# A change to a kernel

A Trainium2 kernel in Tile. Each change is traced through the code before it is run; then its result is given, and at the end why.

## The inputs

From the reference program:

~~~python
D_MODEL = 1024
BATCH = 1
SEQ = 512
DEPTH = 2
CHUNK = 64
N_MIXERS = 2
N_CONV_LAYERS = (DEPTH + 1) // 2
N_SSD_LAYERS = DEPTH // 2
N_MOD = 6
EPS = 1e-6
SC_WIDTH = 3
M_EXPAND = 2
M_D_INNER = M_EXPAND * D_MODEL
M_HEAD_DIM = 64
M_N_HEADS = M_D_INNER // M_HEAD_DIM
M_N_GROUPS = 8
M_HEADS_PER_GROUP = M_N_HEADS // M_N_GROUPS
M_D_STATE = 128
M_CONV_WIDTH = 4
M_CONV_DIM = M_D_INNER + 2 * M_N_GROUPS * M_D_STATE
M_IN_DIM = M_D_INNER + M_CONV_DIM + M_N_HEADS
SSD_CHUNK = CHUNK
D_FF = -(-8 * D_MODEL // (3 * 256)) * 256
kernel_name = "hybrid_shortconv_ssd_streaming_trunk"
_drawn_inputs = setup_inputs
def setup_inputs(seed: int = 0) -> dict:
    key = jax.random.key(seed)
    ks = jax.random.split(key, 20)
    f32 = jnp.float32
    nrm = lambda k, shape, scale: jax.random.normal(k, shape, f32) * scale
    dt_init = jnp.exp(jax.random.uniform(ks[11], (N_SSD_LAYERS, M_N_HEADS), f32,
                                         np.log(1e-3), np.log(1e-1)))
    return {
        "x": nrm(ks[0], (BATCH, SEQ, D_MODEL), 1.0),
        "c": nrm(ks[1], (BATCH, D_MODEL), 1.0),
        "ada_w": nrm(ks[2], (D_MODEL, DEPTH * N_MOD * D_MODEL), 0.5 * D_MODEL ** -0.5),
        "ada_b": nrm(ks[3], (DEPTH * N_MOD * D_MODEL,), 0.02),
        "norm_g": 1.0 + nrm(ks[4], (DEPTH, 4, D_MODEL), 0.02),
        "a_w_in": nrm(ks[5], (N_CONV_LAYERS, D_MODEL, 3 * D_MODEL), D_MODEL ** -0.5),
        "a_conv_w": nrm(ks[6], (N_CONV_LAYERS, SC_WIDTH, D_MODEL), SC_WIDTH ** -0.5),
        "a_w_out": nrm(ks[7], (N_CONV_LAYERS, D_MODEL, D_MODEL), D_MODEL ** -0.5),
        "m_w_in": nrm(ks[8], (N_SSD_LAYERS, D_MODEL, M_IN_DIM), D_MODEL ** -0.5),
        "m_conv_w": nrm(ks[9], (N_SSD_LAYERS, M_CONV_WIDTH, M_CONV_DIM), M_CONV_WIDTH ** -0.5),
        "m_conv_b": nrm(ks[10], (N_SSD_LAYERS, M_CONV_DIM), 0.02),
        "m_dt_bias": dt_init + jnp.log(-jnp.expm1(-dt_init)),
        "m_a_log": jnp.log(jax.random.uniform(ks[12], (N_SSD_LAYERS, M_N_HEADS), f32, 1.0, 16.0)),
        "m_d": 1.0 + nrm(ks[13], (N_SSD_LAYERS, M_N_HEADS), 0.1),
        "m_norm_g": 1.0 + nrm(ks[14], (N_SSD_LAYERS, M_D_INNER), 0.02),
        "m_w_out": nrm(ks[15], (N_SSD_LAYERS, M_D_INNER, D_MODEL), M_D_INNER ** -0.5),
        "f_w_in": nrm(ks[16], (DEPTH, D_MODEL, 2 * D_FF), D_MODEL ** -0.5),
        "f_w_out": nrm(ks[17], (DEPTH, D_FF, D_MODEL), D_FF ** -0.5),
    }
def setup_inputs(seed=0):
    import zlib
    import numpy as np
    out = dict(_drawn_inputs(seed))
    spreads = {}
    factors = {'norm_g': 2.715, 'm_conv_b': 8.0, 'm_d': 28.264, 'm_norm_g': 42.831}
    for name, (base, spread) in spreads.items():
        noise = np.random.default_rng([zlib.crc32(name.encode()), seed]).standard_normal(out[name].shape)
        drawn = base * np.exp(spread * noise) if base else spread * noise
        out[name] = __import__('jax').numpy.asarray(drawn.astype(out[name].dtype))
    for name, factor in factors.items():
        out[name] = (out[name] * factor).astype(out[name].dtype)
    return out
~~~

## The kernel

This version passes the check below. Parts that the changes do not touch are left out, as marked.

~~~python
from contextlib import ExitStack
import concourse.bass as bass
import concourse.tile as tile
from concourse import mybir
from concourse.masks import make_identity, make_upper_triangular
from concourse._compat import with_exitstack
F32 = mybir.dt.float32
F32R = mybir.dt.float32r
AF = mybir.ActivationFunctionType
ALU = mybir.AluOpType
AX = mybir.AxisListType
PSUM = bass.MemoryType.PSUM
DRAM = bass.MemoryType.DRAM
P = 128
T = 512
# ... lines 16 to 18 left out
NF = DFF // P
# ... lines 20 to 26 left out
HALVES = (slice(0, 256), slice(256, 512))
FULL = slice(0, 512)
MUL, ADD, SUB = ALU.mult, ALU.add, ALU.subtract
# ... lines 30 to 36 left out
):
# ... lines 38 to 45 left out
    wst_p = ctx.enter_context(tc.tile_pool(name="wst", bufs=2))
# ... lines 47 to 105 left out
    def ada_fold(acc, dst):
        dve.tensor_reduce(dst, acc.rearrange("p (b r) -> p b r", r=32), axis=AX.X, op=ADD, apply_transpose=True)
    def ada_fin(col0, part, bank=aux_ps):
# ... lines 109 to 112 left out
        for b in range(4):
            r = slice(b * 32, (b + 1) * 32)
# ... lines 115 to 120 left out
        elif kind == 2:
# ... lines 122 to 127 left out
    def ada_stage(j0, n, stage):
        res = []
        for b in range(2):
            c0 = b * D + j0 * P
            parts = []
            for q in range(n):
                st = stage()
                rows = slice(q * D // n, (q + 1) * D // n)
                dma(st, ada_w[rows, c0:c0 + n * P].rearrange("(k p) f -> p k f", p=P))
                parts.append(st)
            res.append(parts)
# ... lines 139 to 165 left out
    def split_w(src, dst, nk):
        act.copy(dst[:, 0, :nk, :], src)
        dve.tensor_tensor(dst[:, 1, :nk, :], src, dst[:, 0, :nk, :].bitcast(F32), SUB)
    def load_w(srcs, nk=KD, k0=0, later=None):
# ... lines 170 to 175 left out
        for b in range(o // P):
# ... lines 177 to 180 left out
            else:
                later.append((lambda sw=sw, w=w: act.copy(w[:, 0, :nk, :], sw),
                              lambda sw=sw, w=w: dve.tensor_tensor(w[:, 1, :nk, :], sw,
                                                                   w[:, 0, :nk, :].bitcast(F32), SUB)))
            res.append(w)
        return res
    def load_wo(m, hf, k0, nk, later=None, stage=None):
        src = m[k0 * P:(k0 + nk) * P, hf * T:(hf + 1) * T].rearrange("(k p) f -> p k f", p=P)
        if stage is None:
            st = wst_p.tile([P, 4, T], F32, tag="wst", name="wsto")
            dma(st[:, :nk, :], src)
        res = []
        for k in range(0, nk, 2):
# ... lines 194 to 196 left out
            else:
                sk = stage()
                dma(sk, src[:, k:k + 2, :])
            if later is None:
                split_w(sk, w, 2)
            else:
                later.append(lambda sk=sk, w=w: split_w(sk, w, 2))
            res += [(k0 + k, w, 0), (k0 + k + 1, w, 1)]
        return res
    def load_lead(srcs, tile4, later=None):
# ... lines 207 to 215 left out
        for b in range(o // P):
            parts = [tile4([P, 2, 4, P], F32R, "whl4") for _ in range(2)]
            for i, w in enumerate(parts):
                def op(w=w, src=st[:, 4 * i:4 * i + 4, b * P:(b + 1) * P]):
                    split_w(src, w, 4)
                if later is None:
                    op()
                else:
                    later.append(op)
            res.append(parts)
# ... lines 226 to 228 left out
    def mm3(dst, w, kk, a, sl, start, stop):
        pe.matmul(dst, w_at(w, 0, kk), a[:, 0, sl], start=start, stop=False)
        pe.matmul(dst, w_at(w, 0, kk), a[:, 1, sl], start=False, stop=False)
        pe.matmul(dst, w_at(w, 1, kk), a[:, 0, sl], start=False, stop=stop)
# ... lines 233 to 263 left out
    def make_h(s, j, hj, src, sl):
# ... lines 265 to 267 left out
        def value():
            us.append(t2("u")[:, :n])
            dve.tensor_scalar(us[0], src, acol[:, s * 8 + j:s * 8 + j + 1], mods[:, q:q + 1], MUL, ADD)
        return (value, lambda: act.activation(hj[:, 0, sl], src, AF.Identity, bias=mods[:, q:q + 1],
                                       scale=acol[:, s * 8 + j:s * 8 + j + 1]),
                lambda: dve.tensor_tensor(hj[:, 1, sl], us[0], hj[:, 0, sl].bitcast(F32), SUB))
# ... lines 274 to 291 left out
""".split()
    LATE = 3
    def out_begin(s, w, get_act, K, gg, xn_tile, first, lead, after, stage=None):
        ys = [None, None]
        mk = (mm_ps, aux_ps) if first == "mm" else (aux_ps, mm_ps)
        def mm_tiles(hf, ks, tiles, get=get_act):
            for k, wt, kk in ks:
                a = get(k)
                for t in tiles:
                    tk = slice(t * P, (t + 1) * P)
# ... lines 302 to 320 left out
        class Boundary:
# ... lines 322 to 329 left out
            def cols(self, hf):
                return slice(hf * T, (hf + 1) * T)
# ... lines 332 to 349 left out
            def rt1(self, _, t):
                st = self.st[t]
                st["s1"] = small(1)
                act.activation(st["s1"], st["s2"][:, 1:2], AF.Sqrt, bias=st["b1"], scale=1.0 / D)
            def rc1(self, _, t):
                dve.reciprocal(self.st[t]["s1"], self.st[t]["s1"])
            def x(self, hf, t):
                c = self.cols(hf)
                dve.scalar_tensor_tensor(xt[t][:, c], self.yg[hf, t], self.st[t]["s1"], xt[t][:, c], MUL, ADD)
                if s == 3:
                    dma(out[0, t * P:(t + 1) * P, c], xt[t][:, c])
            def x_end(self):
                for q, put in zip(HALVES, (dma_s, dma)):
                    c = slice(T + q.start, T + q.stop)
                    dve.scalar_tensor_tensor(xt[3][:, c], self.yg[1, 3][:, q], self.st[3]["s1"], xt[3][:, c], MUL, ADD)
                    put(out[0, 3 * P:, c], xt[3][:, c])
            def xs(self, hf, t):
# ... lines 367 to 369 left out
                src, ss = xt[t][:, self.cols(hf)], st["s4"][:, hf:hf + 1]
                if (hf, t) == (1, 3):
                    dve.scalar_tensor_tensor(self.xn[t][hf], src, 1.0, src, MUL, MUL, accum_out=ss)
                else:
                    act.activation(self.xn[t][hf], src, AF.Square, accum_out=ss)
# ... lines 375 to 384 left out
            def xn_(self, hf, t):
                dst, src, r = self.xn[t][hf], xt[t][:, self.cols(hf)], self.st[t]["s3"]
                if hf == 0:
                    act.activation(dst, src, AF.Copy, scale=r)
                else:
                    dve.tensor_scalar(dst, src, r, None, MUL)
# ... lines 391 to 397 left out
            def u_(self, hi, j):
                u = self.u[hi, j] = tmp.tile([P, 256], F32, tag="uh", name="u", bufs=2)
                src = self.pt[hi, j // 2][:, j % 2 * 256:(j % 2 + 1) * 256]
                o = (s + 1) * 8 + j
                a, b = acol[:, o:o + 1], mods[:, (s + 1) * 24 + j:(s + 1) * 24 + j + 1]
                if j // 2 % 2 == 1:
                    dve.tensor_scalar(u, src, a, b, MUL, ADD)
                else:
                    act.activation(u, src, AF.Identity, bias=b, scale=a)
            def hi(self, hi, j):
                act.copy(self.h[j][:, 0, HALVES[hi]], self.u[hi, j])
            def lo(self, hi, j):
                sl = HALVES[hi]
                dve.tensor_tensor(self.h[j][:, 1, sl], self.u[hi, j], self.h[j][:, 0, sl].bitcast(F32), SUB)
# ... lines 412 to 420 left out
            def rest(self, i):
                for kk in range(2, KD):
                    mm3(self.acc[i][:, HALVES[1]], self.ws[i], kk, self.h[kk], HALVES[1], False, kk == KD - 1)
# ... lines 424 to 429 left out
        def finish(tail=None, ws=None):
# ... lines 431 to 443 left out
            return bd.h, [bd.acc[i] for i in range(6)], bd.rest, more
# ... lines 445 to 457 left out
    with ExitStack() as ph:
        ada_p.append(ph.enter_context(tc.tile_pool(name="adap", bufs=3, reuse_waits="tile")))
# ... lines 460 to 485 left out
        def lead_load(kp, step=2):
            st = lead_src[kp] = wst_p.tile([P, 2, 768], F32, tag="wst", name="wst_l")
            for k in range(0, 2, step):
                yield
                for i, c0 in enumerate((D, 2 * D, 0)):
# ... lines 491 to 498 left out
        def lead_split(kp, ks, q, part):
            w, src = lead[kp][q], lead_src[kp][:, ks, (slice(0, T), slice(T, 768))[q]]
            if part == 0:
                act.copy(w[:, 0, ks, :], src)
            else:
                dve.tensor_tensor(w[:, 1, ks, :], src, w[:, 0, ks, :].bitcast(F32), SUB)
# ... lines 505 to 533 left out
        def busy(dst, n):
            for _ in range(n):
                pe.matmul(dst, ident, ident, start=True, stop=True)
# ... lines 537 to 543 left out
        with tc.manual_schedule(engines={PE_ENGINE, mybir.EngineType.SP, mybir.EngineType.Activation,
# ... lines 545 to 566 left out
            rows_stat(0, slice(0, D), dve, ss[:, 0:1])
# ... lines 568 to 570 left out
            rows_scale(0, slice(0, D), dve)
# ... lines 572 to 574 left out
            rows_stat(1, slice(0, D), act, ss[:, 1:2])
            rows_root(1, ss[:, 1:2])
            rows_recip(1)
            rows_scale(1, slice(0, D), act)
# ... lines 579 to 582 left out
            rows_stat(2, slice(0, D), dve, ss[:, 2:3])
            rows_root(2, ss[:, 2:3])
            s2, b1 = small(2), small(1)
            rows_stat(3, slice(0, T), dve, s2[:, 0:1])
            rows_stat(3, slice(T, D), act, s2[:, 1:2])
            dve.tensor_scalar(b1, s2[:, 0:1], 1.0 / D, EPS, MUL, ADD)
            rows_recip(2)
            rows_scale(2, slice(0, D), dve)
# ... lines 591 to 598 left out
            rows_scale(3, slice(0, T), dve)
            rows_scale(3, slice(T, D), act)
            for j in range(KD - 1):
                turn(3, j)
            lead_ps = [None] * 6
            hdo = {}
            def acc_of(i):
                if lead_ps[i] is None:
                    lead_ps[i] = (aux_ps if i < 2 else mm_ps)("li")
                return lead_ps[i]
# ... lines 609 to 614 left out
            def step(name):
# ... lines 616 to 618 left out
                elif name == "q7":
                    xtr.append(aux_ps("xtr"))
# ... lines 621 to 624 left out
                elif kind == "A":
# ... lines 626 to 634 left out
                elif kind in "ETR":
                    next(mods_[int(i)])
                elif kind in "uHl":
# ... lines 638 to 640 left out
                    hdo[j]["uHl".index(kind)]()
                elif kind == "w":
# ... lines 643 to 645 left out
                    lead_split(kk // 2, slice(kk % 2, kk % 2 + 1) if kk < 2 else slice(0, 2),
                               "lb".index(name[2]), "cs".index(name[1]))
# ... lines 648 to 650 left out
                elif name[:2] == "k0" and name[2] in "abc":
                    kmm(0, int(name[3]), ("abc".index(name[2]),))
# ... lines 653 to 661 left out
            def ada_begin(n):
                quarters.extend((c0, kh) for c0 in ada_sets[:n] for kh in range(4))
                del ada_sets[:n]
# ... lines 665 to 669 left out
            def ada_load():
                if quarters:
# ... lines 672 to 674 left out
                    ada_st.append((c0, kh, st))
            def ada_steps():
                n = 0
                while ada_st:
# ... lines 679 to 683 left out
                    for k in range(2):
                        ada_madd(acc, st[:, k, :], kh * 2 + k)
                        if k:
                            ada_load()
                            if kh == 3:
                                ada_fold(acc, part[:, n % 2 * 16:n % 2 * 16 + 16])
                                if n % 2:
                                    fins.append(ada_fin(c0 - 512, part, mm_ps if len(fins) == 2 else aux_ps))
# ... lines 692 to 715 left out
            def gate_b(j, psb):
# ... lines 717 to 719 left out
                acts.append(a)
                return lambda: dve.tensor_tensor(a[:, 1, :], u, a[:, 0, :].bitcast(F32), SUB)
# ... lines 722 to 726 left out
            gate_c(0, lead_ps[0])
            split(0)
            gate_c(1, lead_ps[1])
            gate_v(0, lead_ps[2])
            split(1)
            gate_v(1, lead_ps[3])
            taps(0)
            lows = [gate_b(0, lead_ps[4])]
            taps(1)
            lows.append(gate_b(1, lead_ps[5]))
# ... lines 737 to 739 left out
            for k in range(18):
# ... lines 741 to 743 left out
                elif k == 14:
                    ops = next(parts[0])
                    splits += [(op,) for op in ops]
                tiles.append(in_chunk(ws[k], h))
                if i == 0 and k:
                    lows.append(gate_b(jp - 1, tiles[k - 1]))
                elif i in (1, 2):
                    gate_c(jp + i - 1, tiles[k - 1])
                elif i in (3, 4):
                    gate_v(jp + i - 3, tiles[k - 1])
                    taps(jp + i - 3)
                elif i == 5:
                    lows.append(gate_b(jp, tiles[k - 1]))
# ... lines 757 to 773 left out
                if k == 13:
                    ggs.append(make_gg(0, gg_tile))
# ... lines 776 to 789 left out
            tail.append(load_wo(w_out0, 1, KD - 4, 4, todo[4], ada_tile))
# ... lines 791 to 798 left out
        h, lead_ps, rest, more = begun
# ... lines 800 to 802 left out
        def gate(f, pst):
            gates[f] = t2("g")
            act.activation(gates[f], pst, AF.Silu)
        def up(f, pst):
            g, a = gates[f], act_tile(f"ff{f}")
            dve.tensor_mul(g, pst, g)
            act.copy(a[:, 0, :], g)
            acts.append(a)
            lows.append(lambda: dve.tensor_tensor(a[:, 1, :], g, a[:, 0, :].bitcast(F32), SUB))
# ... lines 812 to 820 left out
        def sums(n):
            for _ in range(n):
                have = len(fins)
                next(madds, None)
                if len(fins) > have:
                    todo.append(ada_end(have))
        with tc.manual_schedule(engines={PE_ENGINE, mybir.EngineType.SP, mybir.EngineType.Activation,
# ... lines 828 to 830 left out
            for i, f in ((0, 0), (2, 0), (1, 1), (3, 1), (4, 2), (5, 3)):
                rest(i)
                if i in (2, 3):
                    up(f, lead_ps[i])
                    sums(1)
                    low_parts()
                else:
                    gate(f, lead_ps[i])
# ... lines 839 to 842 left out
            for k in range(2 * NF - 6):
                if k % 2 == 0 and k < 2 * NF - 10:
                    load_pair(k // 2 + 1)
                elif k == 2 * NF - 10:
                    ops = next(parts[0])
                    splits += [(op,) for op in ops]
                tiles.append(in_chunk(ws[k], h))
# ... lines 850 to 852 left out
                if j < 2 and k > 2:
                    gate(4 + 2 * q + j, tiles[k - 1])
                elif k:
                    up(2 + 2 * q + j, tiles[k - 1])
# ... lines 857 to 860 left out
                if k == 2 * NF - 12:
                    ggs.append(make_gg(1, gg_tile))
            up(NF - 1, tiles[-1])
# ... lines 864 to 872 left out
        h, lead_ps, rest, wz1 = begun
        assert not ada_sets and not quarters
    with ExitStack() as ph:
# ... lines 876 to 893 left out
        def dt_steps(raw):
# ... lines 895 to 926 left out
            dve.tensor_tensor(z, pc[:, P:2 * P], cs2, SUB)
# ... lines 928 to 948 left out
        def conv4(pst, cidx, dst):
# ... lines 950 to 956 left out
            act.activation(dst, u, AF.Silu)
# ... lines 958 to 960 left out
        class Group:
# ... lines 962 to 970 left out
            def weights(self, i):
# ... lines 972 to 974 left out
                elif i == 1:
# ... lines 976 to 979 left out
            def conv(self, i, pst):
                g = self.g
                dst, c = ((self.xs[0], 2 * g), (self.xs[1], 2 * g + 1), (self.bt, 16 + g), (self.ct, 24 + g))[i]
                return conv4(pst, c, dst)
# ... lines 984 to 991 left out
            def step_a(self):
# ... lines 993 to 1017 left out
                for cc in range(NCH):
                    sl = slice(cc * P, (cc + 1) * P)
# ... lines 1020 to 1027 left out
            def states(self):
# ... lines 1029 to 1036 left out
                for cc, src in ((1, ps01[:, 1, :]), (2, ps2[:, 0, :])):
                    dve.tensor_tensor(hv(prev[:, cc, :]), hv(prev[:, cc - 1, :]),
                                      dec[:, 4 * g:4 * g + 4, cc].unsqueeze(2).to_broadcast([P, 4, HD]), MUL)
                    dve.tensor_add(prev[:, cc, :], prev[:, cc, :], src)
            def e_sub(self, q):
                e = self.e[:, 2 * q:2 * q + 2]
                for hh in range(2):
                    for cc in range(NCH):
                        sl = slice(cc * P, (cc + 1) * P)
                        hd = 4 * self.g + 2 * q + hh
                        dve.tensor_scalar(e[:, hh, sl], e[:, hh, sl], cs_tok[:, hd, cc:cc + 1], 0.0,
                                          SUB, ALU.min)
# ... lines 1049 to 1057 left out
            def step_c(self, q):
                g = self.g
                pyo = aux_ps("yo")
                for cc in range(1, NCH):
                    sl = slice(cc * P, (cc + 1) * P)
# ... lines 1063 to 1065 left out
                for cc in range(NCH):
                    sl = slice(cc * P, (cc + 1) * P)
# ... lines 1068 to 1087 left out
                ygs.append(y0)
            def split_sq(self):
# ... lines 1090 to 1092 left out
                dve.tensor_tensor(lo, self.accg, hi.bitcast(F32), SUB)
# ... lines 1094 to 1111 left out
        def y_act(k):
# ... lines 1113 to 1116 left out
            dve.tensor_tensor(a[:, 1, :], ygs[k], a[:, 0, :].bitcast(F32), SUB)
# ... lines 1118 to 1127 left out
        with tc.manual_schedule(engines={PE_ENGINE, mybir.EngineType.Activation, mybir.EngineType.DVE}):
            cur, nxt, nn = Group(0), Group(1), Group(2)
            nxt.weights(0)
            convs = [cur.conv(i, lead_ps[1 + i]) for i in range(4)]
            rest(0)
            raw = dt_raw(lead_ps[0])
            rest(1)
# ... lines 1135 to 1139 left out
            rest(2)
# ... lines 1141 to 1144 left out
            rest(3)
            next(convs[2])
            rest(4)
            next(convs[3])
            rest(5)
# ... lines 1150 to 1161 left out
            cur.project_z(0, lead_ps[5])
# ... lines 1163 to 1167 left out
            for i in range(2):
                conv2.append(nxt.project(i))
# ... lines 1170 to 1178 left out
            conv2.append(nxt.project(2))
# ... lines 1180 to 1189 left out
            conv2.append(nxt.project(3))
# ... lines 1191 to 1206 left out
            for g in range(1, NG - 1):
# ... lines 1208 to 1231 left out
                conv2.append(nxt.project(2))
# ... lines 1233 to 1237 left out
                conv2.append(nxt.project(3))
# ... lines 1239 to 1267 left out
            ops = next(parts[0])
            for op in ops[:3]:
                op()
            cur.step_a()
            for op in ops[3:]:
                op()
            next(parts[0])
            for q in range(2):
                cur.e_mul(q)
            for op in next(parts[0]):
                op()
            cur.states()
            next(parts[0])
            for op in next(parts[0]):
                op()
            ops = next(parts[1])
            for op in ops[:5]:
                op()
            cur.step_cc()
            next(parts[0])
            cur.sums()
            cur.root()
            cur.norm()
        for op in ops[5:]:
            op()
        with tc.manual_schedule(engines={PE_ENGINE}):
            next(parts[1])
            core.close()
            bp.append(ph.enter_context(tc.tile_pool(name="bp", bufs=13, reuse_waits="tile")))
            gg2.append(make_gg(2, lambda: tile4b([P, D], F32, "gg")))
            begun = out_finish(parts)
    PRODUCTS = (("A", "b11", "a11"), ("B", "b21", "a12"), ("C", "b22", "a12"), ("A", "b22", "a11"),
                ("D", "b12", "s1"), ("A", "b11", "a21"), ("A", "b21", "a22"))
    with ExitStack() as ph:
        fo = ph.enter_context(tc.tile_pool(name="fo", bufs=3, reuse_waits="tile"))
        fb = ph.enter_context(tc.tile_pool(name="fb", bufs=1, reuse_waits="tile"))
        h, lead_ps, rest, more = begun
        w1, w2 = f_w_in[1], f_w_out[1]
        NP = NF // 2
        gates = {}
        tq = [fb.tile([P, 2, 2, 4, 256], F32R, tag=f"w2t{i}", name=f"tq{i}") for i in range(2)]
        sums_w = fb.tile([P, 2, 2, 4, P], F32, tag="w2t2", name="sg")
        raw = fb.tile([P, NF, T], F32, tag="raw", name="raw")
        s1t = fb.tile([P, NP, 256], F32, tag="s1t", name="s1t")
        units = [(0, 1), (2, 3)] + [(p,) for p in range(4, NP)]
        unit_of = {p: i for i, u in enumerate(units) for p in u}
        rows_of = {}
        def w2_rows(p, n=1):
            return w2[2 * p * P:(2 * p + 2 * n) * P, :].rearrange("(i c p) f -> p i c f", p=P, c=2)
        def w2_tile(i):
            n = len(units[i])
            if i < 3:
                t = fb.tile([P, n, 2, D], F32, tag=f"w2t{i}", name=f"w2t{i}")
            else:
                t = wst_p.tile([P, 1, 2, D], F32, tag="wst", name="w2s")
            rows_of[i] = (t[:, :, 0, :], t[:, :, 1, :])
        def w2_load(i, *names):
            u = units[i]
            for name in names:
                r, c = int(name[1]) - 1, int(name[2]) - 1
                dma(b_(i, name), w2_rows(u[0], len(u))[:, :, r, c * T:(c + 1) * T])
        def b_(i, name, q=None):
            t = rows_of[i][int(name[1]) - 1][:, :, slice(0, T) if name[2] == "1" else slice(T, D)]
            return t if q is None else t[:, q, :]
        def a_(name, p, n=1):
            if name == "s1":
                return s1t[:, p:p + n, :]
            c = int(name[2]) - 1
            v = raw[:, 2 * p:2 * (p + n), :].rearrange("p (i c) t -> p i c t", c=2)
            return v[:, :, c, slice(0, 256) if name[1] == "1" else slice(256, T)]
# ... lines 1338 to 1351 stand in the diff
        UN = 16
        LO, HI = HALVES
        FACTORS = {"P1": ("X", 0, "A"), "P2": ("X", 4, "B"), "P3": ("S", 0, "C"), "P4": ("Z", 4, "A"),
                   "P5": ("Y", 0, "C"), "P6": ("Y", 4, "A"), "P7": ("Z", 0, "A")}
        staged, wts, banks, outs = {}, {}, {}, {}
        def w1_cols(u, f, kh=None):
            c0 = u % 2 * DFF + (4 + u // 2 * 2 + f) * P
            rows = slice(0, D) if kh is None else slice(kh * T, (kh + 1) * T)
            return w1[rows, c0:c0 + P].rearrange("(k p) f -> p k f", p=P)
        def add_(dst, src):
            pool.dma_start(dst, src, accum_op=ADD)
        def fetch(u):
            st, sg = wst_p.tile([P, 16, P], F32, tag="wst", name="wsu"), sums_w[:, u % 2]
            staged[u] = st, sg
            if u < UN:
                dma(sg[:, 0], w1_cols(u, 1, 0))
                dma(sg[:, 1], w1_cols(u, 1, 1))
            if u:
                dma(st[:, 8:12, :], w1_cols(u - 1, 1, 0))
            dma(st[:, 0:8, :], w1_cols(u, 0))
            if u:
                dma(st[:, 12:16, :], w1_cols(u - 1, 1, 1))
            if u < UN:
                add_(flat2(sg[:, 0]), flat2(sg[:, 1]))
            if u:
                add_(flat2(st[:, 8:12, :]), flat2(staged[u - 1][0][:, 0:4, :]))
        def flat2(ap):
            return ap.rearrange("p k f -> p (k f)")
        def split(dst, src):
            act.copy(dst[:, 0], src)
            dve.tensor_tensor(dst[:, 1], src, dst[:, 0].bitcast(F32), SUB)
        def whole():
            return whl_p.tile([P, 2, 8, P], F32R, tag="whl", name="whl")
        def split_x(u):
            wts["X", u] = whole()
            split(wts["X", u], staged[u][0][:, 0:8, :])
        def split_y(u):
            wts["Y", u] = whole()
            split(wts["Y", u], staged[u][1].rearrange("p s k f -> p (s k) f"))
        def split_z(u):
            wts["Z", u] = whole()
            split(wts["Z", u], staged[u + 1][0][:, 8:16, :])
        def split_s(u):
            wts["S", u] = fo.tile([P, 2, 4, P], F32R, tag="ao", name="wss")
            split(wts["S", u], staged[u][0][:, 4:8, :])
        def sum_y(u):
            st, sg = staged[u]
            dve.tensor_add(sg[:, 1], sg[:, 0], st[:, 0:4, :])
        def sum_s(u):
            st, sg = staged[u]
            dve.tensor_add(st[:, 4:8, :], sg[:, 1], st[:, 4:8, :])
        def moving(q, k, hl):
            if q in ("P1", "P2"):
                return h[k + (4 if q == "P2" else 0)][:, hl, LO]
            if q == "P3":
                return h[4 + k][:, hl, HI]
            i = ("P5", "P6", "P7", "P4").index(q)
            return tq[i // 2][:, i % 2, hl, k, :]
        def product(u, q):
            kind, k0, r = FACTORS[q]
            if q in ("P1", "P5", "P2"):
                banks[r, u] = (aux_ps if r == "B" else mm_ps)(f"s{r}")
            dst, w = banks[r, u][:, LO], wts[kind, u]
            for k in range(4):
                for i, (wl, al) in enumerate(((0, 0), (0, 1), (1, 0))):
                    pe.matmul(dst, w[:, wl, k0 + k, :], moving(q, k, al), skip_group_check=True,
                              start=q in ("P1", "P5", "P2") and k == 0 and i == 0, stop=k == 3 and i == 2)
        def out_of(u, f):
            if (u, f) not in outs:
                outs[u, f] = raw[:, 4 + u // 2 * 2 + f, :] if u % 2 else t2("g")
            return outs[u, f]
        def keep(u, r, f, part):
            act.copy(out_of(u, f)[:, part], banks[r, u][:, LO])
        def c11(u):
            dve.tensor_add(out_of(u, 0)[:, LO], banks["B", u][:, LO], out_of(u, 0)[:, LO])
        def c12(u):
            o, f = out_of(u, 0), 4 + u // 2 * 2
            dve.tensor_add(o[:, HI], banks["C", u][:, LO], o[:, HI])
            if u % 2:
                dve.tensor_mul(o, o, gates[f])
            else:
                gates[f] = o
                act.activation(o, o, AF.Silu)
        def c22(u):
            o = out_of(u, 1)
            dve.scalar_tensor_tensor(o[:, HI], banks["A", u][:, LO], -1.0, o[:, HI], MUL, SUB)
            if u % 2 == 0:
                act.activation(o[:, HI], o[:, HI], AF.Silu)
        def c21(u):
            o, f = out_of(u, 1), 5 + u // 2 * 2
            act.activation(o[:, LO], banks["A", u][:, LO], AF.Copy if u % 2 else AF.Silu, scale=-1.0)
            if u % 2:
                dve.tensor_mul(o, o, gates[f])
                raw_done(f)
            else:
                gates[f] = o
        even = list(range(NP))
        odd = [4, 0, 1, 2, 3] + list(range(5, NP))
        steps = [(i, p) for i in range(7) for p in (odd if i % 2 else even)]
        NT = (len(steps) + 1) // 2
        w_of, a_of = {}, {}
        def w_prep(n):
            w = whl_p.tile([P, 2, 2, T], F32R, tag="whl", name="whlo")
            part = steps[2 * n:2 * n + 2]
            us = {unit_of[p] for _, p in part}
            if len(us) == 1 and len(part) == 2:
                todo = [(slice(0, 2), b_(us.pop(), PRODUCTS[part[0][0]][1]))]
            else:
                todo = [(slice(q, q + 1), b_(unit_of[p], PRODUCTS[i][1])[:, units[unit_of[p]].index(p):][:, :1])
                        for q, (i, p) in enumerate(part)]
            for sl, srcw in todo:
                act.copy(w[:, 0, sl, :], srcw)
                dve.tensor_tensor(w[:, 1, sl, :], srcw, w[:, 0, sl, :].bitcast(F32), SUB)
            w_of[n] = w
        def a_prep(n):
            a = fo.tile([P, 2, 2, 256], F32R, tag="ao", name="ao")
            part = steps[2 * n:2 * n + 2]
            if len(part) == 2 and part[0][0] == part[1][0] and part[1][1] == part[0][1] + 1:
                todo = [(slice(0, 2), part[0], 2)]
            else:
                todo = [(slice(q, q + 1), st, 1) for q, st in enumerate(part)]
            for sl, (i, p), m in todo:
                srca = a_(PRODUCTS[i][2], p, m)
                act.copy(a[:, 0, sl, :], srca)
                dve.tensor_tensor(a[:, 1, sl, :], srca, a[:, 0, sl, :].bitcast(F32), SUB)
            for _, (i, p), m in todo:
                if i == 0:
                    dve.tensor_tensor(a_("a11", p, m), a_("s1", p, m), a_("a11", p, m), SUB)
                elif i == 1:
                    dve.tensor_add(a_("a12", p, m), a_("a12", p, m), a_("a11", p, m))
            a_of[n] = a
        bank = {}
        def products(tiles):
            for sub in range(2):
                for n in tiles:
                    for q, (i, p) in enumerate(steps[2 * n:2 * n + 2]):
                        r = PRODUCTS[i][0]
                        if r not in bank:
                            bank[r] = [(mm_ps if r == "C" else aux_ps)(f"c{r}{t}") for t in range(2)]
                        first = i == {"A": 0, "B": 1, "C": 2, "D": 4}[r] and p == (odd if i % 2 else even)[0]
                        last = p == (odd if i % 2 else even)[-1]
                        w, a, tk = w_of[n], a_of[n], slice(sub * P, (sub + 1) * P)
                        for k, (hl, al) in enumerate(((0, 0), (1, 0), (0, 1))):
                            pe.matmul(bank[r][sub], a[:, al, q, tk], w[:, hl, q, :],
                                      start=first and k == 0, stop=last and k == 2, skip_group_check=True)
        with tc.manual_schedule(engines={PE_ENGINE, mybir.EngineType.SP, mybir.EngineType.Activation,
# ... lines 1498 to 1507 stand in the diff
                add_(b_(i, "b21"), b_(i, "b22"))
            va = wst_p.tile([P, 4, T], F32, tag="wst", name="va")
            vb = [fo.tile([P, 2, T], F32, tag="ao", name="vb") for _ in range(2)]
            fetch(0)
# ... lines 1512 to 1565 stand in the diff
                if u + 2 <= UN:
                    fetch(u + 2)
                elif last:
                    tail = []
                    n12 = load_w([(w1, 21 * P, P), (w1, DFF + 20 * P, P)], later=tail)
                product(u, "P1")
# ... lines 1572 to 1580 stand in the diff
                keep(u, "A", 0, LO)
# ... lines 1582 to 1587 stand in the diff
                    product(v, "P4")
                c11(u)
                split_z(u)
                if not last:
                    sum_y(u + 1)
                    sum_s(u + 1)
                product(u, "P6")
                if u:
                    c21(v)
                if last:
                    for op in tail[0]:
                        op()
                    n3 = load_w([(w1, DFF + 21 * P, P)], later=tail)
                else:
                    split_y(u + 1)
                product(u, "P3")
                keep(u, "A", 0, HI)
                if not last:
                    split_s(u + 1)
            u = UN - 1
            w2_tile(0)
            w2_load(0, "b11", "b21")
            w2_tile(2)
            w2_load(2, "b11", "b21", "b22", "b12")
            w2_load(0, "b22", "b12")
            tiles = [in_chunk(wts["X", UN], h)]
            c12(u)
            for op in tail[1]:
                op()
            product(u, "P7")
# ... lines 1618 to 1623 stand in the diff
            gate(21, tiles[1])
            w2_tile(1)
            w2_load(1, "b11")
            w2_tile(3)
            w2_load(3, "b11")
            tiles.append(in_chunk(n12[1], h))
            c21(u)
            a_prep(0)
            w_prep(0)
            tiles.append(in_chunk(n3[0], h))
            up(20, tiles[2])
            w2_tile(4)
            w2_load(4, "b11")
            w2_load(1, "b21")
# ... lines 1638 to 1643 stand in the diff
            late = range(5, len(units))
            for i in late:
                w2_load(i, "b11")
            w2_load(3, "b21")
            w2_load(4, "b21")
            for i in late:
                w2_load(i, "b21")
            for i in (1, 3, 4, *late):
                w2_load(i, "b22", "b12")
            for n in (2, 3):
                w_prep(n)
            a_prep(2)
            for i in (0, 2, 1, *range(3, len(units))):
                t1(i)
            st = [{"s2": small(2), "s1": small(1), "b1": small(1)} for _ in range(4)]
            spare = {n: rows_of[i][0][:, 0, T:] for n, i in
                     (("junk", 3), ("gg0", 5), ("gg1", 6), ("c22_0", 7), ("c22_1", 8))}
            gg = (spare["gg0"], spare["gg1"])
            got = {}
            def square(t, part, src):
                act.activation(spare["junk"], src, AF.Square, accum_out=st[t]["s2"][:, part:part + 1])
            def mean(t):
                dve.tensor_scalar(st[t]["b1"], st[t]["s2"][:, 0:1], 1.0 / D, EPS, MUL, ADD)
            def root(t):
                act.activation(st[t]["s1"], st[t]["s2"][:, 1:2], AF.Sqrt, bias=st[t]["b1"], scale=1.0 / D)
                dve.reciprocal(st[t]["s1"], st[t]["s1"])
            def gated(src, hf, dst):
                dve.tensor_mul(dst, src, gg[hf])
                return dst
            def x_new(t, hf, yg, parts=(FULL,), puts=(dma,)):
                for c, put in zip(parts, puts):
                    cx = slice(hf * T + c.start, hf * T + c.stop)
                    dve.scalar_tensor_tensor(xt[t][:, cx], yg[:, c], st[t]["s1"], xt[t][:, cx], MUL, ADD)
                    put(out[0, t * P:(t + 1) * P, cx], xt[t][:, cx])
            def behind(n):
# ... lines 1679 to 1688 stand in the diff
                        act.copy(got["11", t], bank["A"][t])
                    elif n == 10:
                        dve.tensor_add(got["11", t], got["11", t], bank["B"][t])
                    elif n == 16:
                        got["12", t] = t2("c12")
                        act.copy(got["12", t], bank["C"][t])
                    elif n == 21:
                        dve.tensor_tensor(got["12", t], got["12", t], bank["A"][t], SUB)
                    elif n == 27:
                        dve.tensor_add(got["12", t], got["12", t], bank["D"][t])
                        got["22", t] = spare[f"c22_{t}"]
                        act.copy(got["22", t], bank["D"][t])
                    elif n in (29, 30):
                        if t == n - 29:
                            square(t, 0, got["11", t])
                            square(t, 1, got["12", t])
                    elif n == 32:
                        dve.tensor_tensor(got["22", t], got["22", t], bank["A"][t], SUB)
                    elif n == 34:
                        square(2 + t, 0, got["22", t])
                        mean(t)
                        mean(2 + t)
                    elif n == 35:
                        root(t)
                        gated(got["22", t], 1, got["22", t])
                if n == 35:
                    for t in range(2):
                        for hf, c in enumerate(("11", "12")):
                            x_new(t, hf, gated(got[c, t], hf, got[c, t]))
            for n in range(NT - 3):
                products([n])
                if n < 34:
                    behind(n)
                if n == 26:
                    for hf in range(2):
                        dma(gg[hf], gate_d[3, 4 * hf:4 * hf + 4].rearrange("j p -> (j p)").partition_broadcast(P))
                if n + 4 < NT:
                    w_prep(n + 4)
                if n + 3 < NT:
                    a_prep(n + 3)
                if n >= 34:
                    behind(n)
            products(range(NT - 3, NT))
            for t in range(2):
                square(2 + t, 1, bank["A"][t])
                yg = gated(bank["A"][t], 0, t2("yg"))
                root(2 + t)
                if t == 0:
                    x_new(2, 0, yg)
                    x_new(2, 1, got["22", 0])
                else:
                    x_new(3, 1, got["22", 1])
                    x_new(3, 0, yg, HALVES, (dma_s, dma))
_INS = ['x', 'c', 'ada_w', 'ada_b', 'norm_g', 'a_w_in', 'a_conv_w', 'a_w_out', 'm_w_in', 'm_conv_w',
        'm_conv_b', 'm_dt_bias', 'm_a_log', 'm_d', 'm_norm_g', 'm_w_out', 'f_w_in', 'f_w_out']
_OUTS = [((1, 512, 1024), 'float32')]
def kernel(**inputs):
    import numpy as _np
    import concourse.bacc as _bacc
    import concourse.tile as _tile
    from concourse import mybir as _mybir
    from concourse.bass_utils import run_bass_kernel_spmd as _run
    nc = _bacc.Bacc("TRN2", target_bir_lowering=False, num_devices=1, dynamic_dma_scratch_size=1024)
    arrays, args = {}, []
    for name in _INS:
        a = _np.ascontiguousarray(inputs[name])
        arrays[f"in_{name}_dram"] = a
        args.append(nc.dram_tensor(f"in_{name}_dram", a.shape, _mybir.dt.from_np(a.dtype), kind="ExternalInput").ap())
    for i, (shape, dtype) in enumerate(_OUTS):
        dt = _mybir.dt.from_np(_np.dtype(dtype))
        args.append(nc.dram_tensor(f"out_{i}_dram", shape, dt, kind="ExternalOutput").ap())
# ... lines 1760 to 1764 left out
~~~

## The check

Each version is built for the chip and then run in the instruction-level simulator with its race detector on. The run must end, and the outputs must be finite and agree with the reference within bounds. A version can fail by a data race, a semaphore race, a deadlock, NaN or inf, wrong values, a read of memory that it has not written, or a refusal by the build. The simulator fills memory that was never written with NaN and refuses most reads of bytes that still belong to an earlier tile. Tile gives a tile its slot at its first write; tiles of one tag take their slots in the order in which the code first writes them, while other ready work may be reordered; a deadlock over slots is found when the kernel is built.

## Change 1, to the kernel above

~~~diff
--- before.py
+++ after.py
@@ -1338,14 +1338,20 @@
         def gate(f, pst):
             gates[f] = t2("g")
             act.activation(gates[f], pst, AF.Silu)
-        def s13(p, n):
-            dve.tensor_tensor(a_("s1", p, n), a_("a21", p, n), a_("a22", p, n), SUB)
-            dve.tensor_tensor(a_("a21", p, n), a_("a11", p, n), a_("a21", p, n), SUB)
+        pending = []
         def raw_done(f):
             if f % 4 == 3:
-                s13(f // 2 - 1, 2)
+                p, n = f // 2 - 1, 2
             elif f == NF - 1:
-                s13(f // 2, 1)
+                p, n = f // 2, 1
+            else:
+                return
+            pending.append(lambda: dve.tensor_tensor(a_("s1", p, n), a_("a21", p, n), a_("a22", p, n), SUB))
+            pending.append(lambda: dve.tensor_tensor(a_("a21", p, n), a_("a11", p, n), a_("a21", p, n), SUB))
+        def s13(n=1):
+            for op in pending[:n]:
+                op()
+            del pending[:n]
         def up(f, pst):
             dve.tensor_mul(raw[:, f, :], pst, gates[f])
             raw_done(f)
@@ -1498,10 +1504,12 @@
                                          mybir.EngineType.DVE, mybir.EngineType.Pool}):
             def t1(i):
                 add_(b_(i, "b12"), b_(i, "b11"))
-            def t3(p):
-                i = unit_of[p]
-                q = units[i].index(p)
-                pool.tensor_tensor(b_(i, "b11", q), b_(i, "b22", q), b_(i, "b11", q), SUB)
+            def t3_load(i):
+                for q, p in enumerate(units[i]):
+                    dma_s(b_(i, "b11", q), w2_rows(p)[:, 0, 0, T:])
+            def t3(i):
+                for q, p in enumerate(units[i]):
+                    add_(b_(i, "b11", q), w2_rows(p)[:, 0, 1, T:])
             def t2_(i):
                 add_(b_(i, "b22"), b_(i, "b12"))
             def t4(i):
@@ -1512,54 +1520,61 @@
             def value(j):
                 dst = va[:, j, :] if j < 4 else vb[j // 2 - 2][:, j % 2, :]
                 dve.tensor_add(dst, h[j][:, 0, :].bitcast(F32), h[j][:, 1, :].bitcast(F32))
-            def t_low(dst, src, sign=1.0):
+            def t_hi(dst, src, sign=1.0):
                 act.activation(dst[0], src, AF.Copy, scale=sign)
+            def t_lo(dst, src, sign=1.0):
                 if sign == 1.0:
                     dve.tensor_tensor(dst[1], src, dst[0].bitcast(F32), SUB)
                 else:
                     dve.scalar_tensor_tensor(dst[1], src, sign, dst[0].bitcast(F32), MUL, SUB)
             def tq_of(i, ks):
                 return [tq[i // 2][:, i % 2, hl, ks, :] for hl in range(2)]
-            def t_one():
-                dve.tensor_tensor(va[:, :, LO], va[:, :, LO], va[:, :, HI], SUB)
-                t_low(tq_of(0, slice(0, 4)), va[:, :, LO])
-            def t_two(b):
-                k = slice(2 * b, 2 * b + 2)
+            one, three = tq_of(0, slice(0, 4)), tq_of(2, slice(0, 4))
+            half = [slice(2 * b, 2 * b + 2) for b in range(2)]
+            def t_four(b):
+                k = half[b]
+                dve.tensor_tensor(vb[b][:, :, LO], vb[b][:, :, HI], vb[b][:, :, LO], SUB)
+                t_hi(tq_of(3, k), vb[b][:, :, LO])
+                t_lo(tq_of(3, k), vb[b][:, :, LO])
+            rest(0)
+            gate(0, lead_ps[0])
+            for j in range(4):
+                value(j)
+            dve.tensor_tensor(va[:, :, LO], va[:, :, LO], va[:, :, HI], SUB)
+            t_hi(one, va[:, :, LO])
+            rest(2)
+            value(4)
+            value(5)
+            t_lo(one, va[:, :, LO])
+            rest(1)
+            value(6)
+            value(7)
+            for b, k in enumerate(half):
                 dve.tensor_tensor(va[:, k, HI], vb[b][:, :, HI], va[:, k, HI], SUB)
                 dve.tensor_add(vb[b][:, :, HI], vb[b][:, :, HI], va[:, k, LO])
-                t_low(tq_of(1, k), vb[b][:, :, HI], -1.0)
-            def t_three():
-                t_low(tq_of(2, slice(0, 4)), va[:, :, HI])
-            def t_four(b):
-                k = slice(2 * b, 2 * b + 2)
-                dve.tensor_tensor(vb[b][:, :, LO], vb[b][:, :, HI], vb[b][:, :, LO], SUB)
-                t_low(tq_of(3, k), vb[b][:, :, LO])
-            for i, f in ((0, 0), (2, 0), (1, 1), (3, 1), (4, 2), (5, 3)):
-                rest(i)
-                if i in (2, 3):
-                    up(f, lead_ps[i])
-                else:
-                    gate(f, lead_ps[i])
-                if i == 1:
-                    for j in range(4):
-                        value(j)
-                elif i == 3:
-                    t_one()
-                elif i == 4:
-                    for j in range(4, 8):
-                        value(j)
+                t_hi(tq_of(1, k), vb[b][:, :, HI], -1.0)
+            gate(1, lead_ps[1])
+            t_hi(three, va[:, :, HI])
+            rest(3)
+            for b, k in enumerate(half):
+                t_lo(tq_of(1, k), vb[b][:, :, HI], -1.0)
+            t_lo(three, va[:, :, HI])
+            fetch(1)
+            rest(4)
+            gate(2, lead_ps[4])
+            split_x(0)
+            sum_y(0)
+            rest(5)
+            gate(3, lead_ps[5])
             acc = in_chunk(more[0], h)
-            split_x(0)
-            for b in range(2):
-                t_two(b)
-            sum_y(0)
+            up(0, lead_ps[2])
             split_y(0)
-            t_three()
-            fetch(1)
+            up(1, lead_ps[3])
             acc2 = in_chunk(more[1], h)
             sum_s(0)
+            split_s(0)
             up(2, acc)
-            split_s(0)
+            t_four(0)
             for u in range(UN):
                 v = u - 1
                 last = u == UN - 1
@@ -1572,9 +1587,8 @@
                 if u:
                     c12(v)
                 else:
+                    t_four(1)
                     up(3, acc2)
-                    for b in range(2):
-                        t_four(b)
                 split_x(u + 1)
                 if u:
                     product(v, "P7")
@@ -1582,6 +1596,7 @@
                 product(u, "P5")
                 if u:
                     c22(v)
+                    s13()
                 product(u, "P2")
                 keep(u, "C", 1, HI)
                 if u:
@@ -1618,6 +1633,7 @@
             gate(20, tiles[0])
             tiles.append(in_chunk(n12[0], h))
             c22(u)
+            s13(2)
             for op in tail[2]:
                 op()
             product(u, "P4")
@@ -1638,6 +1654,7 @@
             a_prep(1)
             w_prep(1)
             up(21, tiles[3])
+            s13(2)
             ht = [hp.tile([P, 1, D], F32, tag=f"h{j}", name=f"w2h{j}") for j in range(KD)]
             for i in range(5, len(units)):
                 rows_of[i] = (ht[2 * (i - 5)], ht[2 * (i - 5) + 1])
@@ -1679,10 +1696,12 @@
                 for i, u in enumerate(units):
                     if n - 8 == u[-1] // 2:
                         t2_(i)
-                if 14 <= n < 14 + NP:
-                    t3(n - 14)
-                    if n - 14 < len(units):
-                        t4(n - 14)
+                    if n == 13 + i:
+                        t3_load(i)
+                    if n == 15 + i:
+                        t3(i)
+                    if n == 18 + i:
+                        t4(i)
                 for t in range(2):
                     if n == 5:
                         got["11", t] = t2("c11")
~~~

### Trace

1. The diff, hunk by hunk.
   - Hunk 1: `s13(p, n)` becomes a list `pending`. `raw_done(f)` appends two lambdas (writing `s1t` and the a21 quarter of `raw`), and `s13(n=1)` runs and drops the first n.
   - Hunk 2: `t3` on Pool becomes `t3_load` (a `dma_s` into b11 from DRAM) plus an accumulating `add_`.
   - Hunk 3: the opening is reordered (`value`, `t_hi`/`t_lo`, `rest`, gates, `up`, `fetch(1)`, splits). It touches tags wst and ao, `tq`, the lead banks and the gate tiles.
   - Hunk 4: `t_four(1)` moves ahead of `up(3)`, and `t_four(0)` ahead of the loop.
   - Hunk 5: `s13()` follows `c22(v)` when u>0.
   - Hunk 6: `s13(2)` follows the `c22(u)` after the loop.
   - Hunk 7: `s13(2)` follows `up(21, ...)`.
   - Hunk 8: `behind(n)` runs `t3_load` at 13+i, `t3` at 15+i, `t4` at 18+i.

2. Do the lambdas capture the right p and n? Both are locals of one `raw_done` call, so each call has its own cell, and the `else: return` keeps other values of f out. Closures are right.

3. Who pushes, and when? D_FF = 11*256 = 2816, so NF = 22 and NP = 11. A push of two happens when `f % 4 == 3` or f = 21.
   - `up(0)`, `up(1)`, `up(2)` push nothing. `up(3)` in trip u=0 pushes two (p=0, n=2).
   - `c21(u)` calls `raw_done(f)` only for odd u, with `f = 5 + u // 2 * 2`: u=1 gives 5, 3 gives 7, 7 gives 11, 11 gives 15, 15 gives 19.
   - In the loop it is `c21(v)`, v=u-1, so pushes come in trips u=4 (p=2), u=8 (p=4) and u=12 (p=6).
   - `c21(15)` runs after the loop and pushes p=8, n=2. `up(20)` pushes nothing. `up(21)` pushes p=10, n=1.
   - Total: six pushes of two, twelve ops.

4. Who pops? `s13()` runs once in each trip u=1..15, before that trip's `c21(v)`.
   - u=1, 2 take the f=3 pair; u=3, 4 find an empty list (the u=4 push follows its pop).
   - u=5, 6 take the f=7 pair; u=9, 10 the f=11 pair; u=13, 14 the f=15 pair. u=15 finds nothing.
   - After the loop the order is `c22(u)`, `s13(2)`, `product(u, "P4")`, ..., `c21(u)`. At that `s13(2)` the list is empty, so it runs nothing.
   - Then `c21(15)` pushes the f=19 pair, `up(21, tiles[3])` pushes the f=21 pair, and the list holds four. The last `s13(2)` takes `pending[:2]`, the f=19 pair.
   - Two ops stay in the list: `s1t[:, 10] = a21 - a22` and `a21 = a11 - a21` for p=10. No later printed line calls `s13`.

5. Is `s1t[:, 10, :]` written by anything else? The only writes to `s1` go through those lambdas; `a_prep` reads it. So columns of p=10 are never written, while the tile has its slot from the p=0 write.

6. Who reads it first? `steps` has i=0 with p=0..10 at positions 0..10, so n=5 covers (0, 10) and (1, 4). `a_prep(5)`, issued in trip n=2 by `a_prep(n + 3)`, runs `dve.tensor_tensor(a_("a11", p, m), a_("s1", p, m), a_("a11", p, m), SUB)` with p=10. That reads 256 fp32 of `s1t` per partition that nothing wrote. They are NaN or bytes left by an earlier phase's tile; either way the read is of unwritten memory. Later i=4 reads the same block as its operand for product D. The miss is certain on every schedule.

7. Would the missing a21 update matter on its own? It would leave a wrong value for p=10 in the sixth product, but the read in step 6 comes first.

8. Hunk 2 values: formerly `t1` makes b12' = b12+b11, `t2_` makes b22' = b22+b12+b11, and `t3` makes b22'-b11 = b22+b12. Now b12 is loaded from `w2_rows(p)[:, 0, 0, T:]` and b22 added from `[:, 0, 1, T:]`: the same sum. b11's first use ends at n=5, and its next begins at position 55, n=27, prepared at n=23 from unit 2, while `t3(8)` is issued at 23 too, for a different unit. The accumulating DMA follows the load of the same bytes; the Trainium skill's DMA page says an accumulate needs a wait on the earlier DMA, and Tile tracks that write-after-write inside one tile. `t4` at n=18..26 changes b21, whose first use ended at n=10 and whose last starts at n=33. This part closes.

9. Hunk 3: can `fetch(1)` wait for ever on wst? With two slots, va and `fetch(0)` hold them, and the third tile needs va released; va's last reader, `t_lo(three, va[:, :, HI])`, stands just before `fetch(1)`. The ao tag has three slots: two vb and `split_s(0)`. `split_s(1)` in trip 0 waits for vb[0], read last by `t_four(0)` before the loop. Both close.

10. Gates 0 to 3 are now all live before `up(0)`. If `t2` had fewer than four slots, `gate(2)` on ScalarE would wait for `up(0)` on VectorE, which sits behind `split_x(0)`'s subtraction, which needs a ScalarE copy queued after `gate(2)`: a cycle. `t2` is defined in a left-out line. The tail holds two "c11" and two "c12" tiles at once through n=35, which fits at least four slots if the tag is shared. The point stays open and carries no weight against a certain fault.

11. Weighing: hunk 1's queue is short by one drain of two. The forecast is a read of the never-written p=10 block of `s1t` by VectorE in `a_prep(5)`; NaN in the output would be its further effect. The possible slot cycle of step 10 rests on an unseen count and ranks below.

Verdict before the run: it reads memory that it has not written, or goes out of bounds (chance of passing: 4 in 100).

### Result

The version read memory that it had not written, or went out of bounds.

~~~text
RuntimeError: Attempt to read data for sbuf tensor s1t_8560 (id: 985) accessed memory that's potentially conflicting with
  - cbm_7553 (line 889, id: 847)
  - prev_7639 (line 889, id: 858)
~~~

## Trying a fix

Steps 4 to 6 found it: VectorE reads the p=10 block of s1t, the message's tensor, never written because `pending` keeps its last pair. The named tensors cbm_7553 and prev_7639 are likely older owners of those bytes. The drain after `up(21, tiles[3])` must take all four ops.

~~~diff
--- before.py
+++ after.py
@@ -1655,5 +1655,5 @@
             w_prep(1)
             up(21, tiles[3])
-            s13(2)
+            s13(4)
             ht = [hp.tile([P, 1, D], F32, tag=f"h{j}", name=f"w2h{j}") for j in range(KD)]
             for i in range(5, len(units)):
~~~

The final drain now runs the f=19 pair and the f=21 pair, so all twelve ops are issued and p=10 is written long before `a_prep(5)`. Both rows of p=10 are complete by then, and `a_prep(0)` and `a_prep(1)` change only p=0 to 3. No tile or slot is added. The build already passed, which rules out step 10's cycle; what is left is a hidden fault in the new b11 loads and accumulations. Chance of passing: 90 in 100.

The patched version passed the check.

The pass confirms the missing drain, and that the changed opening and the new b11 loads and accumulations hold together with it; none of these was tested alone, and the patched version was not run on a chip. `s13(4)` cures the fault and keeps the change. It gives up nothing of it. The `s13(2)` after the last `c22(u)` still runs on an empty list; the place after `c21(u)` would give it the f=19 pair.

## Why change 1 failed

The check refuses most reads of bytes that still belong to an earlier tile, this VectorE read among them, and a queued write takes effect only when its closure is called. In the original kernel, `raw_done` called `s13(f // 2, 1)` directly, so no list could keep the p = 10 ops.

A chip would be harmed (not run): by the code, the a11 block of p = 10 would become the leftover bytes minus a11, and product D would multiply those bytes.

The trace in hindsight. The forecast was right. Step 4 decided it, by counting each drain against the pushes made before it, and steps 5 and 6 carried the count to the reader. Step 6 had left open NaN or an earlier phase's bytes; the message bears out the second. One detail of step 10 is false: with three slots `gate(2)` would find one free, and `gate(3)`, which stands after the copy of `split_x(0)`, could wait for `up(0)` without a cycle, so the cycle it describes needs fewer than three slots, not fewer than four. Step 10 also rested on the left-out slot count of `t2`; the run reached a memory read, so the build found no slot cycle, and the patched version keeps that gate order. Step 7's missing a21 update is gone too, since `s13(4)` takes both ops of the f = 21 pair.

To carry over. When immediate work is turned into a queue drained at fixed places, list every push and drain in program order through the tail after the loop, and check that each queued write is drained before the first read of what it writes, the last one included. A drain that meets an empty queue does nothing, so a later drain must take the ops that it was meant for.
